# Finer interleaving points and one-at-a-time PSUM bank use in the gated-delta block inverse (`inverse_rest`)

A Trainium2 kernel in Tile, reviewed for correctness before it was run.

## The reference

~~~python
import math
import jax, jax.numpy as jnp
from jax import lax
import numpy as np
D_MODEL = 1024
BATCH = 1
SEQ = 1024
DEPTH = 2
DEC_BATCH = 8
DEC_SEQ = 1
PAST_LEN = 512
PAGE_SIZE = 128
RET_HEADS = 4
RET_DIM = 128
RET_W = RET_HEADS * RET_DIM
ATT_HEADS = 4
ATT_DIM = 128
ATT_W = ATT_HEADS * ATT_DIM
IDX_HEADS = 4
IDX_DIM = 64
TOPK_MAX = 256
Q_BLOCK = 128
RET_CHUNK = 128
GDN_HEADS = 8
GDN_DIM = 128
GDN_W = GDN_HEADS * GDN_DIM
CONV_W = 4
GDN_CHUNK = 64
D_FF = 4 * D_MODEL
ROPE_THETA = 10000.0
KV_ROW = 2 * ATT_DIM + IDX_DIM
EVEN_SPLITS = (RET_W, RET_W, RET_W, RET_W, ATT_W, ATT_DIM, ATT_DIM, IDX_HEADS * IDX_DIM, IDX_DIM, IDX_HEADS)
EVEN_IN = sum(EVEN_SPLITS)
ODD_SPLITS = (3 * GDN_W, GDN_W, GDN_HEADS, GDN_HEADS)
ODD_IN = sum(ODD_SPLITS)
N_EVEN = (DEPTH + 1) // 2
N_ODD = DEPTH // 2
DEEPNORM_ALPHA = (2 * DEPTH) ** 0.25
DEEPNORM_BETA = (8 * DEPTH) ** -0.25
NEG_INF = -1e30
LN_EPS = 1e-5
kernel_name = 'hybrid_retention_dsa_gdn_decoder_step'
def split_cols(a, sizes):
    out, start = [], 0
    for s in sizes:
        out.append(a[..., start:start + s])
        start += s
    return out
def pick_chunk(length, chunk):
    return chunk if length % chunk == 0 else length
def layer_norm(x, g, b):
    xf = x.astype(jnp.float32)
    mu = xf.mean(-1, keepdims=True)
    var = jnp.square(xf - mu).mean(-1, keepdims=True)
    return ((xf - mu) * lax.rsqrt(var + LN_EPS) * g.astype(jnp.float32) + b.astype(jnp.float32)).astype(x.dtype)
def head_norm(x, g):
    xf = x.astype(jnp.float32)
    mu = xf.mean(-1, keepdims=True)
    var = jnp.square(xf - mu).mean(-1, keepdims=True)
    return ((xf - mu) * lax.rsqrt(var + LN_EPS) * g.astype(jnp.float32)).astype(x.dtype)
def rms_norm(x, g):
    xf = x.astype(jnp.float32)
    return xf * lax.rsqrt(jnp.square(xf).mean(-1, keepdims=True) + LN_EPS) * g.astype(jnp.float32)
def l2_norm(x):
    xf = x.astype(jnp.float32)
    return xf * lax.rsqrt(jnp.square(xf).sum(-1, keepdims=True) + 1e-6)
def rope(x, pos):
    d = x.shape[-1]
    inv = ROPE_THETA ** (-jnp.arange(0, d, 2, dtype=jnp.float32) / d)
    ang = pos.astype(jnp.float32)[:, None] * inv[None, :]
    shape = (pos.shape[0],) + (1,) * (x.ndim - 3) + (d // 2,)
    cos, sin = jnp.cos(ang).reshape(shape), jnp.sin(ang).reshape(shape)
    xf = x.astype(jnp.float32)
    x1, x2 = xf[..., : d // 2], xf[..., d // 2:]
    return jnp.concatenate([x1 * cos - x2 * sin, x2 * cos + x1 * sin], -1).astype(x.dtype)
def retention_log_decay():
    return jnp.log(1.0 - 2.0 ** (-5.0 - jnp.arange(RET_HEADS, dtype=jnp.float32)))
def retention_chunked(q, k, v, s0, chunk):
    f32 = jnp.float32
    B, L, H, _ = q.shape
    Dv = v.shape[-1]
    n = L // chunk
    blk = lambda a: jnp.moveaxis(a.astype(f32).reshape(B, n, chunk, H, a.shape[-1]), 1, 0)
    qc, kc, vc = blk(q), blk(k), blk(v)
    lg = retention_log_decay()
    i = jnp.arange(chunk, dtype=f32)
    rel = i[:, None] - i[None, :]
    causal = rel >= 0
    dmat = jnp.where(causal, jnp.exp(lg[:, None, None] * jnp.where(causal, rel, 0.0)), 0.0)
    qdec = jnp.exp(lg[None, :] * (i[:, None] + 1.0))
    kdec = jnp.exp(lg[None, :] * (chunk - 1.0 - i[:, None]))
    cdec = jnp.exp(lg * chunk)
    o_intra = jnp.einsum('nbhij,nbjhe->nbihe', jnp.einsum('nbihd,nbjhd->nbhij', qc, kc) * dmat, vc)
    def step(s, inp):
        qi, ki, vi = inp
        o = jnp.einsum('bihd,bhde->bihe', qi * qdec[None, :, :, None], s)
        s = s * cdec[None, :, None, None] + jnp.einsum('bjhd,bjhe->bhde', ki * kdec[None, :, :, None], vi)
        return s, o
    s, o_inter = lax.scan(step, s0.astype(f32), (qc, kc, vc))
    o = jnp.moveaxis(o_intra + o_inter, 0, 1).reshape(B, L, H, Dv)
    return o, s
def gated_delta_chunked(q, k, v, g, beta, s0, chunk):
    f32 = jnp.float32
    B, L, H, _ = q.shape
    Dv = v.shape[-1]
    n = L // chunk
    blk4 = lambda a: a.astype(f32).reshape(B, n, chunk, H, a.shape[-1]).transpose(1, 0, 3, 2, 4)
    blk3 = lambda a: a.astype(f32).reshape(B, n, chunk, H).transpose(1, 0, 3, 2)
    qc, kc, vc = blk4(q), blk4(k), blk4(v)
    gc = jnp.cumsum(blk3(g), axis=-1)
    bc = blk3(beta)
    i = jnp.arange(chunk)
    tri = i[:, None] >= i[None, :]
    strict = i[:, None] > i[None, :]
    diff = gc[..., :, None] - gc[..., None, :]
    gam = jnp.where(tri, jnp.exp(jnp.where(tri, diff, 0.0)), 0.0)
    kb = kc * bc[..., None]
    m = jnp.where(strict, jnp.einsum('nbhid,nbhjd->nbhij', kb, kc) * gam, 0.0)
    eye = jnp.eye(chunk, dtype=f32)
    t_inv = lax.linalg.triangular_solve(eye + m, jnp.broadcast_to(eye, m.shape), left_side=True, lower=True)
    u = jnp.einsum('nbhij,nbhje->nbhie', t_inv, vc * bc[..., None])
    w = jnp.einsum('nbhij,nbhjd->nbhid', t_inv, kb * jnp.exp(gc)[..., None])
    aqk = jnp.where(tri, jnp.einsum('nbhid,nbhjd->nbhij', qc, kc) * gam, 0.0)
    qg = qc * jnp.exp(gc)[..., None]
    kg = kc * jnp.exp(gc[..., -1:] - gc)[..., None]
    glast = jnp.exp(gc[..., -1])
    def step(s, inp):
        u_i, w_i, qg_i, kg_i, a_i, gl_i = inp
        v_new = u_i - jnp.einsum('bhcd,bhde->bhce', w_i, s)
        o = jnp.einsum('bhcd,bhde->bhce', qg_i, s) + jnp.einsum('bhij,bhje->bhie', a_i, v_new)
        s = s * gl_i[..., None, None] + jnp.einsum('bhcd,bhce->bhde', kg_i, v_new)
        return s, o
    s, o = lax.scan(step, s0.astype(f32), (u, w, qg, kg, aqk, glast))
    return o.transpose(1, 0, 3, 2, 4).reshape(B, L, H, Dv), s
def causal_conv_silu(x, w, buf):
    L = x.shape[1]
    xp = jnp.concatenate([buf.astype(x.dtype), x], axis=1)
    y = sum(xp[:, j:j + L] * w[j] for j in range(CONV_W))
    return jax.nn.silu(y), xp[:, L:]
def dsa_attend(q, qi, wi, qpos, k_all, v_all, ki_all, top_k):
    kpos = jnp.arange(k_all.shape[1])
    causal = kpos[None, :] <= qpos[:, None]
    rel = jax.nn.relu(jnp.einsum('bqhd,bkd->bqhk', qi, ki_all).astype(jnp.float32))
    score = jnp.einsum('bqhk,bqh->bqk', rel, wi.astype(jnp.float32)) * IDX_DIM ** -0.5
    score = jnp.where(causal[None], score, NEG_INF)
    _, idx = lax.top_k(score, top_k)
    valid = idx <= qpos[None, :, None]
    bidx = jnp.arange(k_all.shape[0])[:, None, None]
    k_sel, v_sel = k_all[bidx, idx], v_all[bidx, idx]
    logits = jnp.einsum('bqhd,bqkd->bqhk', q, k_sel).astype(jnp.float32) * ATT_DIM ** -0.5
    prob = jax.nn.softmax(jnp.where(valid[:, :, None, :], logits, NEG_INF), axis=-1)
    return jnp.einsum('bqhk,bqkd->bqhd', prob.astype(v_sel.dtype), v_sel)
def even_mixer(h, pos, kv_past, ret_s0, w_in, w_out, ret_gn, n_q_blocks):
    B, L, _ = h.shape
    rq, rk, rv, rg, aq, ak, av, iq, ik, iw = split_cols(h @ w_in, EVEN_SPLITS)
    rq = rope(rq.reshape(B, L, RET_HEADS, RET_DIM), pos)
    rk = rope(rk.reshape(B, L, RET_HEADS, RET_DIM), pos) * RET_DIM ** -0.5
    rv = rv.reshape(B, L, RET_HEADS, RET_DIM)
    ret_o, ret_s = retention_chunked(rq, rk, rv, ret_s0, pick_chunk(L, RET_CHUNK))
    ret_o = head_norm(ret_o.astype(h.dtype), ret_gn).reshape(B, L, RET_W) * jax.nn.silu(rg)
    aq = rope(aq.reshape(B, L, ATT_HEADS, ATT_DIM), pos)
    ak = rope(ak, pos)
    iq = rope(iq.reshape(B, L, IDX_HEADS, IDX_DIM), pos)
    ik = rope(ik, pos)
    iw = iw * IDX_HEADS ** -0.5
    new_kv = jnp.concatenate([ak, av, ik], -1)
    keys = new_kv if kv_past is None else jnp.concatenate([kv_past.astype(new_kv.dtype), new_kv], 1)
    k_all, v_all, ki_all = split_cols(keys, (ATT_DIM, ATT_DIM, IDX_DIM))
    top_k = min(TOPK_MAX, keys.shape[1] // 4)
    bs = L // n_q_blocks
    blocks = lambda a: jnp.moveaxis(a.reshape((B, n_q_blocks, bs) + a.shape[2:]), 1, 0)
    att = lax.map(lambda a: dsa_attend(a[0], a[1], a[2], a[3], k_all, v_all, ki_all, top_k),
                  (blocks(aq), blocks(iq), blocks(iw), pos.reshape(n_q_blocks, bs)))
    att = jnp.moveaxis(att, 0, 1).reshape(B, L, ATT_W)
    y = jnp.concatenate([ret_o, att], -1) @ w_out
    return y, ret_s, new_kv
def odd_mixer(h, ssm_s0, conv_buf, w_in, w_out, conv_w, a_log, dt_bias, gn):
    B, L, _ = h.shape
    qkv, z, a, b = split_cols(h @ w_in, ODD_SPLITS)
    qkv, new_buf = causal_conv_silu(qkv, conv_w, conv_buf)
    q, k, v = [t.reshape(B, L, GDN_HEADS, GDN_DIM) for t in split_cols(qkv, (GDN_W, GDN_W, GDN_W))]
    q = l2_norm(q) * GDN_DIM ** -0.5
    k = l2_norm(k)
    g = -jnp.exp(a_log.astype(jnp.float32)) * jax.nn.softplus(a.astype(jnp.float32) + dt_bias.astype(jnp.float32))
    beta = jax.nn.sigmoid(b.astype(jnp.float32))
    o, s = gated_delta_chunked(q, k, v, g, beta, ssm_s0, pick_chunk(L, GDN_CHUNK))
    o = rms_norm(o, gn) * jax.nn.silu(z.reshape(B, L, GDN_HEADS, GDN_DIM).astype(jnp.float32))
    y = o.reshape(B, L, GDN_W).astype(h.dtype) @ w_out
    return y, s, new_buf
def run_trunk(x, c, pos, kv_past, ret_s0, ssm_s0, conv_s0, n_q_blocks, p):
    kv_new, ret_new, ssm_new, conv_new = [], [], [], []
    sc = jax.nn.silu(c)
    for l in range(DEPTH):
        mod = (sc @ p['ada_w'][l] + p['ada_b'][l])[:, None, :]
        sh_m, sc_m, gt_m, sh_f, sc_f, gt_f = jnp.split(mod, 6, axis=-1)
        hm = x * (1.0 + sc_m) + sh_m
        if l % 2 == 0:
            i = l // 2
            y, s, kv = even_mixer(hm, pos, kv_past[i], ret_s0[i], p['even_w_in'][i], p['even_w_out'][i],
                                  p['ret_gn'][i], n_q_blocks)
            ret_new.append(s)
            kv_new.append(kv)
        else:
            j = l // 2
            y, s, buf = odd_mixer(hm, ssm_s0[j], conv_s0[j], p['odd_w_in'][j], p['odd_w_out'][j], p['odd_conv'][j],
                                  p['odd_a_log'][j], p['odd_dt_bias'][j], p['odd_gn'][j])
            ssm_new.append(s)
            conv_new.append(buf)
        x = layer_norm(DEEPNORM_ALPHA * x + (1.0 + gt_m) * y, p['ln_g'][l, 0], p['ln_b'][l, 0])
        hf = x * (1.0 + sc_f) + sh_f
        f = jnp.square(jax.nn.relu(hf @ p['mlp_up'][l])) @ p['mlp_down'][l]
        x = layer_norm(DEEPNORM_ALPHA * x + (1.0 + gt_f) * f, p['ln_g'][l, 1], p['ln_b'][l, 1])
    return x, jnp.stack(kv_new), jnp.stack(ret_new), jnp.stack(ssm_new), jnp.stack(conv_new)
def setup_inputs(seed: int = 0) -> dict:
    key = jax.random.key(seed)
    ks = jax.random.split(key, 26)
    f32 = jnp.float32
    n_pages = PAST_LEN // PAGE_SIZE
    n_pool = (DEC_BATCH * n_pages * 5) // 4
    nrm = lambda k, shape, s=1.0: s * jax.random.normal(k, shape, f32)
    perm = jax.random.permutation(ks[5], n_pool)[: DEC_BATCH * n_pages]
    dt = jnp.exp(jax.random.uniform(ks[20], (N_ODD, GDN_HEADS), f32, math.log(1e-3), math.log(1e-1)))
    return {
        'x_prompt': nrm(ks[0], (BATCH, SEQ, D_MODEL)),
        'x_sample': nrm(ks[1], (DEC_BATCH, DEC_SEQ, D_MODEL)),
        'c_prompt': nrm(ks[2], (BATCH, D_MODEL)),
        'c_sample': nrm(ks[3], (DEC_BATCH, D_MODEL)),
        'cache_kv': nrm(ks[4], (N_EVEN, n_pool, PAGE_SIZE, KV_ROW)),
        'page_table': perm.reshape(DEC_BATCH, n_pages).astype(jnp.int32),
        'state_ret': nrm(ks[6], (N_EVEN, DEC_BATCH, RET_HEADS, RET_DIM, RET_DIM), 0.5),
        'state_ssm': nrm(ks[7], (N_ODD, DEC_BATCH, GDN_HEADS, GDN_DIM, GDN_DIM), 0.1),
        'state_conv': nrm(ks[8], (N_ODD, DEC_BATCH, CONV_W - 1, 3 * GDN_W)),
        'ada_w': nrm(ks[9], (DEPTH, D_MODEL, 6 * D_MODEL), 0.2 * D_MODEL ** -0.5),
        'ada_b': nrm(ks[10], (DEPTH, 6 * D_MODEL), 0.02),
        'ln_g': 1.0 + nrm(ks[11], (DEPTH, 2, D_MODEL), 0.02),
        'ln_b': nrm(ks[12], (DEPTH, 2, D_MODEL), 0.02),
        'mlp_up': nrm(ks[13], (DEPTH, D_MODEL, D_FF), D_MODEL ** -0.5),
        'mlp_down': nrm(ks[14], (DEPTH, D_FF, D_MODEL), DEEPNORM_BETA * D_FF ** -0.5),
        'even_w_in': nrm(ks[15], (N_EVEN, D_MODEL, EVEN_IN), D_MODEL ** -0.5),
        'even_w_out': nrm(ks[16], (N_EVEN, RET_W + ATT_W, D_MODEL), DEEPNORM_BETA * (RET_W + ATT_W) ** -0.5),
        'ret_gn': 1.0 + nrm(ks[17], (N_EVEN, RET_HEADS, RET_DIM), 0.02),
        'odd_w_in': nrm(ks[18], (N_ODD, D_MODEL, ODD_IN), D_MODEL ** -0.5),
        'odd_w_out': nrm(ks[23], (N_ODD, GDN_W, D_MODEL), DEEPNORM_BETA * GDN_W ** -0.5),
        'odd_conv': nrm(ks[19], (N_ODD, CONV_W, 3 * GDN_W), CONV_W ** -0.5),
        'odd_a_log': jnp.log(jax.random.uniform(ks[21], (N_ODD, GDN_HEADS), f32, 1.0, 16.0)),
        'odd_dt_bias': dt + jnp.log(-jnp.expm1(-dt)),
        'odd_gn': 1.0 + nrm(ks[22], (N_ODD, GDN_DIM), 0.02),
    }
def reference(x_prompt, x_sample, c_prompt, c_sample, cache_kv, page_table, state_ret, state_ssm, state_conv,
              ada_w, ada_b, ln_g, ln_b, mlp_up, mlp_down, even_w_in, even_w_out, ret_gn,
              odd_w_in, odd_w_out, odd_conv, odd_a_log, odd_dt_bias, odd_gn):
    p = {'ada_w': ada_w, 'ada_b': ada_b, 'ln_g': ln_g, 'ln_b': ln_b, 'mlp_up': mlp_up, 'mlp_down': mlp_down,
         'even_w_in': even_w_in, 'even_w_out': even_w_out, 'ret_gn': ret_gn,
         'odd_w_in': odd_w_in, 'odd_w_out': odd_w_out, 'odd_conv': odd_conv,
         'odd_a_log': odd_a_log, 'odd_dt_bias': odd_dt_bias, 'odd_gn': odd_gn}
    B, T, _ = x_prompt.shape
    Bd, Td, _ = x_sample.shape
    past_len = page_table.shape[1] * cache_kv.shape[2]
    pos_p = jnp.arange(T)
    ret0 = [jnp.zeros((B, RET_HEADS, RET_DIM, RET_DIM), jnp.float32)] * N_EVEN
    ssm0 = [jnp.zeros((B, GDN_HEADS, GDN_DIM, GDN_DIM), jnp.float32)] * N_ODD
    conv0 = [jnp.zeros((B, CONV_W - 1, 3 * GDN_W), x_prompt.dtype)] * N_ODD
    y_prompt, kv_p, ret_p, ssm_p, conv_p = run_trunk(x_prompt, c_prompt, pos_p, [None] * N_EVEN, ret0, ssm0, conv0,
                                                     T // Q_BLOCK, p)
    pos_s = past_len + jnp.arange(Td)
    kv_past = [cache_kv[i][page_table].reshape(Bd, past_len, KV_ROW) for i in range(N_EVEN)]
    y_sample, kv_s, ret_s, ssm_s, conv_s = run_trunk(x_sample, c_sample, pos_s, kv_past,
                                                     [state_ret[i] for i in range(N_EVEN)],
                                                     [state_ssm[j] for j in range(N_ODD)],
                                                     [state_conv[j] for j in range(N_ODD)], 1, p)
    return (y_prompt, y_sample, kv_p, kv_s, ret_p, ret_s, ssm_p, ssm_s, conv_p, conv_s)
_drawn_inputs = setup_inputs
def setup_inputs(seed=0):
    import zlib
    import numpy as np
    out = dict(_drawn_inputs(seed))
    spreads = {}
    factors = {'ret_gn': 8.0, 'odd_gn': 8.0}
    for name, (base, spread) in spreads.items():
        noise = np.random.default_rng([zlib.crc32(name.encode()), seed]).standard_normal(out[name].shape)
        drawn = base * np.exp(spread * noise) if base else spread * noise
        out[name] = __import__('jax').numpy.asarray(drawn.astype(out[name].dtype))
    for name, factor in factors.items():
        out[name] = (out[name] * factor).astype(out[name].dtype)
    return out
~~~

## The kernel before

This version passed the check below.

Parts that the change does not touch are left out, as marked.

~~~python
import numpy as np
import concourse.bass as bass
import concourse.tile as tile
from concourse import mybir
import concourse._compat as _compat
def _quiet(msg, *args, **kwargs):
    pass
_compat.warn_once_per_call_stack = _quiet
_compat.log.warn_once_per_call_stack = _quiet
F32 = mybir.dt.float32
F32R = mybir.dt.float32r
I32 = mybir.dt.int32
AF = mybir.ActivationFunctionType
OP = mybir.AluOpType
AX = mybir.AxisListType
PSUM = bass.MemoryType.PSUM
DRAM = bass.MemoryType.DRAM
D = 1024
NP = 1024
NS = 8
T = NP + NS
CH = 128
NCH = NP // CH
BLK = [(0, 384), (384, 768), (768, T)]
BLK4 = [(0, 256), (256, 512), (512, 768), (768, T)]
HB4 = [(0, 256), (256, 512), (512, 772), (772, T)]
ALPHA = float(4 ** 0.25)
EPS = 1e-5
BIG = 3.0e38
NEG = -float(2 ** 100)
PAST = 512
E_IN = 3140
C_RQ, C_RK, C_RV, C_RG = 0, 512, 1024, 1536
C_AQ, C_AK, C_AV, C_IQ, C_IK = 2048, 2560, 2688, 2816, 3072
QKV = 3072
ISQ = float(128 ** -0.5)
def _constants():
# ... lines 38 to 53 left out
    parts = {
# ... lines 55 to 68 left out
        't0': (i[:, None, None] // 64 * 8 + np.arange(8)[None, :, None]
               == np.arange(16)[None, None, :]).astype(f).reshape(CH, 128),
# ... lines 71 to 81 left out
LGAM = [float(np.log(1.0 - 2.0 ** (-5.0 - h))) for h in range(4)]
class _Ring:
    def __init__(self, pool, n, shape, dt, name):
        self.t = [pool.tile(shape, dt, name=f'{name}{i}') for i in range(n)] if pool else n
# ... lines 86 to 104 left out
class _Step:
# ... lines 106 to 131 left out
    def wload(self, src, k, m):
# ... lines 133 to 135 left out
        with self.tc.high_priority(offset=self.ahead):
            nc.sync.dma_start(r, src.rearrange("(k p) m -> p k m", p=128))
            nc.scalar.copy(hi[:, :k * m], raw[:, :k * m])
            nc.vector.tensor_tensor(lo[:, :k * m], raw[:, :k * m], hi[:, :k * m], op=OP.subtract)
        v = lambda x: x[:, :k * m].rearrange("p (k m) -> p k m", k=k)
        return v(hi), v(lo)
# ... lines 142 to 152 left out
    def dense(self, tiles, blk_major, X=None, ks=range(8), after=None, only=None, ws=None):
        X = X or self.xk
# ... lines 155 to 180 left out
    def work(self, n=1 << 30):
        while n and self.jobs:
            n -= 1
            if next(self.jobs[0], self) is self:
                self.jobs.pop(0)
    def tick(self):
        self.beat += 1
        q = self.lanes[self.beat % 2]
        q = q or self.lanes[1 - self.beat % 2]
        if q and next(q[0], self) is self:
            q.pop(0)
    def finish(self, g):
        for q in self.lanes:
            while g in q:
                if next(q[0], self) is self:
                    q.pop(0)
    def drain(self):
# ... lines 198 to 205 left out
    def rsqrt(self, out, x, n, m, scr=None):
        V = self.nc.vector
        y, t = scr or [self.sm.tile([128, 8], F32, name=k, tag=k, bufs=2)[:n, :m] for k in ('rsi', 'rst')]
# ... lines 209 to 215 left out
    def setup(self, cn):
        nc, a = self.nc, self.a
        self.cst = {}
        self.consts(0, self.cp.tile([128, _CUTS[1]], F32, name='cst'))
# ... lines 220 to 223 left out
        self.scT = self.cp.tile([128, 8, 32], F32, name='scT')
# ... lines 225 to 230 left out
        self.modT = [self.cp.tile([128, 48, 9], F32, name=f'mod{l}') for l in range(2)]
    def vectors(self):
        nc, a = self.nc, self.a
        self.abT = self.cp.tile([128, 2, 48], F32, name='abT')
# ... lines 235 to 247 left out
        self.lnT = self.cp.tile([128, 2, 2, 2, 8], F32, name='lnT')
        nc.vector.tensor_copy(self.lnT.rearrange("p g l s j -> p (g l s j)"), p[:, 128:192])
        self.gnT = self.cp.tile([128, 5], F32, name='gnT')
        nc.vector.tensor_copy(self.gnT, p[:, 192:197])
        self.cwT = self.cp.tile([128, 4, 24], F32, name='cwT')
        nc.vector.tensor_copy(self.cwT.rearrange("p w j -> p (w j)"), p[:, 256:352])
        self.resS = self.cp.tile([128, 8, 8], F32, name='resS')
        self.accS = self.cp.tile([128, 8, 8], F32, name='accS')
        self.outT = self.dr.tile([4, 128, NP], F32, name='outT')
        self.resD = self.dr.tile([128, 8 * NP], F32, name='resD')
        self.hD = self.dr.tile([32, 128, T], F32, name='hD')
# ... lines 259 to 300 left out
    def coefs(self, l_ln, s_ln, l, i):
        nc = self.nc
        hs = self.sm.tile([128, 8, 9], F32, name='HS', tag='HS', bufs=2)
        nc.vector.tensor_scalar(hs, self.mod(l, i + 1), 1.0, None, op0=OP.add)
        if l_ln is None:
            return hs, self.mod(l, i), None, None
        g = self.lnT[:, 0, l_ln, s_ln, :]
        b = self.lnT[:, 1, l_ln, s_ln, :]
        hb = self.sm.tile([128, 8, 9], F32, name='HB', tag='HB', bufs=2)
# ... lines 310 to 313 left out
        ra = self.sm.tile([128, 8], F32, name='RA', tag='RA', bufs=2)
        rb = self.sm.tile([128, 8], F32, name='RB', tag='RB', bufs=2)
# ... lines 316 to 318 left out
    def weave(self, n):
        while n and self.under:
            n -= 1
            if next(self.under[0][1], self) is self:
                self.under.pop(0)
    def settle(self, t=T):
        while self.under and self.under[0][0] < t:
            self.weave(1)
    def res(self, c0, w, x=None):
        x = self.n8 if x is None else x
        p = c0 // 512
        return x[:, 4096 * p:4096 * p + 4096].rearrange("p (k t) -> p k t", k=8)[:, :, c0 - 512 * p:c0 - 512 * p + w]
    def spread(self, c0, w, ns, co, to_dram, ring):
# ... lines 332 to 334 left out
        for ft in range(8):
# ... lines 336 to 338 left out
            r = res[:, ft]
            if ra is None:
                nc.scalar.mul(r, ps[:, :w], ALPHA)
            else:
# ... lines 343 to 345 left out
            nc.scalar.activation(self.XH[:, ft, c0:c0 + w], ps[:, :w], AF.Identity, scale=hs[:, ft, 0:1],
                                 bias=hb[:, ft, 0:1])
            nc.vector.tensor_tensor(self.XL[:, ft, c0:c0 + w], h, self.XH[:, ft, c0:c0 + w], op=OP.subtract)
            yield
        if to_dram:
# ... lines 351 to 357 left out
    def spread_fast(self, p, co, ring):
        nc = self.nc
        V = nc.vector
# ... lines 361 to 365 left out
        for k in range(4):
# ... lines 367 to 379 left out
            b12, b11, b22, b21 = [v0[:, i] for i in range(4)]
            V.tensor_tensor(v1[:, 0], b12, b11, op=OP.subtract)
            V.tensor_tensor(b12, b22, b12, op=OP.subtract)
            V.tensor_tensor(v1[:, 1], b22, v1[:, 0], op=OP.subtract)
            V.tensor_tensor(v1[:, 2], b21, v1[:, 1], op=OP.subtract)
            runs = [(0, 4)] + [r for r in ((4, 7), (4, 5), (5, 7), (4, 6), (6, 7))
                               if r in (((4, 7),), ((4, 5), (5, 7)), ((4, 6), (6, 7)), ((4, 7),))[0 if p else k]]
            for a, b in runs:
# ... lines 388 to 390 left out
                nc.scalar.copy(hi, src)
                V.tensor_tensor(lo, src, hi, op=OP.subtract)
            two = lambda x: x.rearrange("p (a b) t -> p a b t", a=2)[:, :, k]
            nc.sync.dma_start(two(self.res(512 * p, 512, self.resD)), two(res))
            yield
    def spread_samples(self, v, co, fast=False):
        nc = self.nc
        hs, hb, ra, rb = co
        if ra is None:
            nc.vector.tensor_scalar(self.resS, v, ALPHA, None, op0=OP.mult)
        else:
# ... lines 402 to 404 left out
        h = self.sm.tile([128, 8, 8], F32, name='hS', tag='hS', bufs=2)
# ... lines 406 to 408 left out
        if not fast:
            nc.scalar.copy(self.XH[:, :, NP:T], h)
            nc.vector.tensor_tensor(self.XL[:, :, NP:T], h, self.XH[:, :, NP:T], op=OP.subtract)
    def normed(self, b, ring, final):
        nc = self.nc
# ... lines 414 to 416 left out
        for g in (2 * (b % 2),):
            zz = []
            mv = self.sm.tile([128, 2, 2], F32, name='mv', tag='mv', bufs=2)
            rs = self.sm.tile([128, 2], F32, name='rs2', tag='rs2', bufs=2)
            nb = self.sm.tile([128, 2], F32, name='nb2', tag='nb2', bufs=2)
            for j in range(2):
# ... lines 423 to 426 left out
                st = self.sm.tile([128, 2, 6], F32, name='st', tag='st', bufs=3)
# ... lines 428 to 454 left out
    def normed_samples(self, ring, then):
        nc = self.nc
        V = nc.vector
        x = self.resS
        m, v, rs = [self.sm.tile([128, 8], F32, name=n, tag=n, bufs=1) for n in ('nsm', 'nsv', 'nsr')]
        q = self.sm.tile([128, 8, 8], F32, name='nsq', tag='nsq', bufs=1)
# ... lines 461 to 465 left out
        V.tensor_scalar(m, m, 1.0 / D, None, op0=OP.mult)
        V.tensor_tensor(x, x, e(m), op=OP.subtract)
        V.tensor_tensor(q, x, x, op=OP.mult)
        yield
# ... lines 470 to 529 left out
    def gates(self, l, i):
        g = self.sm.tile([128, 8, 9], F32, name='G1', tag='G1', bufs=2)
# ... lines 532 to 550 left out
    def out_proj(self, w, l, after):
# ... lines 552 to 559 left out
        X = lambda k: self.xk(k)
# ... lines 561 to 566 left out
    def up_pass(self, src, j, halves, c4s, banks, steps=0, act=False):
        nc = self.nc
        V = nc.vector
# ... lines 570 to 578 left out
        c4 = [[x[:, w * i:w * i + w] for i in range(4)] for x, w in zip(c4s, wd)]
        sub = lambda o, x, y: V.tensor_tensor(o, x, y, op=OP.subtract)
        def product(a, c, bank, start, ev):
            t = self.r_a()
# ... lines 583 to 599 left out
        X, Y, Q = range(3)
# ... lines 601 to 609 left out
        def ev5(c, o):
            nc.scalar.copy(c[2], o)
            q = banks[0 if c is c4[0] else 1][Q][:, :o.shape[1]]
            add(c[2], q, c[2])
        product(a11, 4, X, False, ev5)
# ... lines 615 to 617 left out
        def ev4(c, o):
            i = 0 if c is c4[0] else 1
            p, w = halves[i], wd[i]
            add(c[3], o, c[3])
# ... lines 622 to 630 left out
    def mlp(self, l):
        nc = self.nc
        up, down = self.a['mlp_up'][l], self.a['mlp_down'][l]
        W, N = self.W, self.N
        g = self.gates(l, 5)
        B = self.bank
# ... lines 637 to 640 left out
        G = 8
# ... lines 642 to 668 left out
        def stage(ck, pl):
            for i in range(4):
                x = st()
                nc.sync.dma_start(x, self.hD[4 * ck + i])
                nc.scalar.copy(pl[i], x)
                nc.vector.tensor_tensor(pl[4 + i], x, pl[i], op=OP.subtract)
                yield
        first = stage(*order[0])
# ... lines 677 to 682 left out
        for n, (ck, pl) in enumerate(order):
            X = lambda k: (pl[k], pl[4 + k])
# ... lines 685 to 728 left out
    def arena(self, cp):
        self.W, self.N = [None] * 10, [None] * 14
        self.renew(self.W, range(10))
        n8 = cp.tile([128, 8 * NP + 8], F32, name='N0')
        self.N[:8] = [n8[:, NP * i:NP * i + NP] for i in range(7)] + [n8[:, 7 * NP:8 * NP + 8]]
        self.renew(self.N, range(8, 14))
        self.M = cp.tile([128, 576], F32, name='M')
        self.n8 = n8[:, :8 * NP]
    def renew(self, x, slots, dt=F32):
        for i in slots:
            n = ([1056] * 7 + [1059] * 2 + [T], [0] * 8 + [T, T, T, 1040, 1040, T])[x is self.N][i]
            name = 'WN'[x is self.N] + str(i)
            x[i] = self.cp.tile([128, n], dt, name=name, tag=name)
    def resid_back(self, ks=range(8)):
        for k in ks:
            self.nc.sync.dma_start(self.n8[:, NP * k:NP * k + NP], self.resD[:, NP * k:NP * k + NP])
    def fast_tiles(self):
        W, N = self.W, self.N
# ... lines 747 to 749 left out
    def run(self, stop=None):
        nc, tc, a = self.nc, self.tc, self.a
        with tc.tile_pool(name='cp', bufs=1) as self.cp, tc.tile_pool(name='sm', bufs=2) as self.sm, \
                tc.tile_pool(name='wp', bufs=1) as self.wp, \
                tc.tile_pool(name='dr', bufs=1, space=DRAM) as self.dr, \
                tc.tile_pool(name='ps', bufs=1, space=PSUM) as self.ps:
            self.bank = [self.ps.tile([128, 512], F32, name=f'bank{i}') for i in range(8)]
# ... lines 757 to 760 left out
            self.XH, self.XL = [self.cp.tile([128, 8, T], F32R, name=n) for n in ('XH', 'XL')]
            self.arena(self.cp)
            W, N = self.W, self.N
# ... lines 764 to 801 left out
    def rope(self, raw, tabs, half, out, sw=None):
        nc = self.nc
        sw = self.r_raw() if sw is None else sw
        for p in range(0, raw.shape[0], 2 * half):
            nc.sync.dma_start(sw[p:p + half], raw[p + half:p + 2 * half])
# ... lines 807 to 810 left out
    def natural(self, src, out, tag, scale=None, rows=128):
        nc = self.nc
        for g in range(2):
# ... lines 814 to 819 left out
            i = p[:, :4 * rows].rearrange("p (j r) -> p j r", j=4)
            if scale is None:
                nc.scalar.copy(o, i)
            else:
                nc.scalar.mul(o, i, scale)
    def sample_rows(self, src, out, tag, rows=128, scale=None):
        nc = self.nc
        p = self.side(tag)
        nc.tensor.transpose(p[:8, :rows], src[:rows, NP:T], self.ident[:rows, :rows])
        if scale is None:
            nc.vector.tensor_copy(out, p[:8, :rows])
        else:
            nc.vector.tensor_scalar(out, p[:8, :rows], scale, None, op0=OP.mult)
    def even(self):
        nc, tc, a = self.nc, self.tc, self.a
        w = a['even_w_in'][0]
        W, N = self.W, self.N
        mis = _Carve(self.M)
        S = {4: N[0][:, 0:640], 2: N[0][:, 640:1024], 3: N[7][:, 0:512], 5: N[2][:, :768], 6: N[3][:, :896],
             7: N[4][:, :1024]}
        SS = N[7][:32, 512:1025]
        aqS, akS, avS = mis(128, 8, 4), mis(128, 8), mis(128, 8)
        dd = [self.dr.tile(list(x), F32, name=n) for n, x in (('aqD', (4, 128, T)), ('akD', (128, T)),
# ... lines 843 to 845 left out
    def even_proj(self, mis, w, S, SS, aqS, akS, avS, aqD, akD, vD):
# ... lines 847 to 849 left out
        W, N = self.W, self.N
# ... lines 851 to 1069 left out
    def row_norm(self, x, n, m, pre):
        nc = self.nc
        st = self.sm.tile([128, 4, 6], F32, name='st4', tag='st4', bufs=2)
        mv = self.sm.tile([128, 4, 2], F32, name='mv4', tag='mv4', bufs=2)
        sc = self.sm.tile([128, 4], F32, name='sc4', tag='sc4', bufs=2)
        nb = self.sm.tile([128, 4], F32, name='nb4', tag='nb4', bufs=2)
# ... lines 1076 to 1078 left out
        var = mv[:n, :m, 1]
        if pre is not None:
            nc.vector.tensor_scalar(var, var, pre, pre, op0=OP.mult, op1=OP.mult)
        nc.vector.tensor_scalar(var, var, EPS, None, op0=OP.add)
        self.rsqrt(sc[:n, :m], var, n, m)
        if pre is not None:
            nc.vector.tensor_scalar(sc[:n, :m], sc[:n, :m], pre, None, op0=OP.mult)
        nc.vector.scalar_tensor_tensor(nb[:n, :m], mv[:n, :m, 0], -1.0, sc[:n, :m], op0=OP.mult, op1=OP.mult)
# ... lines 1087 to 1090 left out
    def parts8(self, p, dst, lo):
        nc = self.nc
        nc.scalar.copy(dst[:72], p[:72])
        x = slice(lo, lo + 8)
        nc.vector.tensor_tensor(dst[x], p[x], dst[x], op=OP.subtract)
    def outer8(self, r, k, u, tag):
        nc = self.nc
# ... lines 1098 to 1135 left out
    def ret_samples_out(self, n, qS, kS, vS, gS, oS):
# ... lines 1137 to 1156 left out
        nc.scalar.copy(self.XH[x], gS)
        nc.vector.tensor_tensor(self.XL[x], gS, self.XH[x], op=OP.subtract)
    def search_init(self, mis, S, SS, junk):
        nc = self.nc
# ... lines 1161 to 1231 left out
    def mask_bias(self, S, col, kq, t):
        V = self.nc.vector
        rows, n = S.shape
        T_ = self.sel[2].bitcast(F32)[:rows, col:col + 1]
        g, sums = [self.sm.tile([128, 1], F32, name=x, tag=x, bufs=2)[:rows] for x in ('gk', 'gs')]
# ... lines 1237 to 1252 left out
    def gather_pages(self, ptab):
# ... lines 1254 to 1256 left out
        self.pages = [self.dr.tile([4, 128, 320], F32, name=f'pages{b}') for b in range(8)]
# ... lines 1258 to 1269 left out
    def new_key(self, q, k, out, tag):
# ... lines 1271 to 1273 left out
        t = self.sm.tile([32, 8], F32, name='nk', tag='nk', bufs=2)
        nc.vector.tensor_tensor(t, p[:32, 0:8], self.c('wm')[:32], op=OP.mult)
        nc.vector.tensor_reduce(out, t, axis=AX.X, op=OP.add)
    def sample_scores(self, ep, iqT, ikT, iwn, SS, slots, scr):
# ... lines 1278 to 1280 left out
        iwD = self.dr.tile([8, 4], F32, name='iwD')
# ... lines 1282 to 1287 left out
        R = scr[:32, 0:513]
# ... lines 1289 to 1308 left out
    def attention(self, smo, tiles, S, SS, aqD, akD, vD, aqS, akS, avS):
# ... lines 1310 to 1315 left out
        L, PT = _ring(l0, l1, l2), _ring(p0[:, :T], p1, p2, b1[:, :T])
# ... lines 1317 to 1320 left out
        for r in range(8):
# ... lines 1322 to 1326 left out
            sm = self.sm.tile([128, 4], F32, name='sum', tag='sum', bufs=3)
            for h in range(4):
                l = L()
                mx = self.sm.tile([128, 2], F32, name='mx', tag='mx', bufs=4)
# ... lines 1331 to 1359 left out
            nc.scalar.copy(self.XH[x], v4(p))
            nc.vector.tensor_tensor(self.XL[x], v4(p), self.XH[x], op=OP.subtract)
            if r < 4:
                t = PT()[:, :NP]
                nc.gpsimd.dma_start(t, self.outT[r])
                nc.scalar.copy(self.XH[:, r, :NP], t)
                nc.vector.tensor_tensor(self.XL[:, r, :NP], t, self.XH[:, r, :NP], op=OP.subtract)
        for _ in smp:
            pass
    def sample_attention(self, SS, aqS, akS, avS):
# ... lines 1370 to 1373 left out
        L = z_[:32, 256:769]
# ... lines 1375 to 1392 left out
        mx = self.sm.tile([128, 2], F32, name='mxS', tag='mxS', bufs=1)
# ... lines 1394 to 1423 left out
        nc.scalar.copy(self.XH[x], o)
        nc.vector.tensor_tensor(self.XL[x], o, self.XH[x], op=OP.subtract)
    def odd(self):
        nc, tc, a = self.nc, self.tc, self.a
        w = a['odd_w_in'][0]
        self.banks(d=2, x=4, c=1, o=1)
        for t in ('tn', 'iv', 'm', 't2'):
            self.rings[t] = self.rings['x']
        self.ahead, self.urgent = 100, 6000
        W, N = self.W, self.N
        CY = 1056
# ... lines 1435 to 1446 left out
        TT, Pt2 = TP[0:64], TP
        Up, Pt, Tp, NM = [s2(128, 8, 32) for _ in range(4)]
        tmp = N[12][:, 256:384].rearrange("p (a b) -> p a b", a=8)
        r_S, r_W, r_R, r_cc = [_ring(*[s3(*x) for _ in range(n)]) for n, x in
# ... lines 1451 to 1455 left out
        nbD = [self.dr.tile([8, 4, 32, 32], F32, name=f'nbD{i}') for i in range(2)]
        ubD = [self.dr.tile([8, 4, 32, 32], F32, name=f'ubD{i}') for i in range(2)]
        onD = self.dr.tile([8, 128, NP], F32, name='onD')
# ... lines 1459 to 1499 left out
        sm8 = lambda n: self.sm.tile([128, 8], F32, name=n, tag=n, bufs=2)
# ... lines 1501 to 1510 left out
        nc.vector.memset(TT, 0.0)
        nc.vector.memset(Up, 0.0)
        for x in ubD:
            nc.gpsimd.dma_start(x.rearrange("a b c d -> (a b c d)").rearrange("(p n) -> p n", p=128),
                                Up.rearrange("p a b -> p (a b)"))
        def head(h, kT, qT, vT, cc, x, before):
            gch, ekg, bh = [gt[n][:, h] for n in ('gc', 'ekg', 'beta')]
# ... lines 1518 to 1534 left out
            for c in range(8):
                y = slice(128 * c, 128 * c + 128)
                nc.vector.scalar_tensor_tensor(E[:, y], U[:, y], gch[:, c:c + 1], self.c('em'), op0=OP.subtract,
                                               op1=OP.min)
            nc.scalar.activation(E, E, AF.Exp)
# ... lines 1540 to 1553 left out
            for g in range(2):
# ... lines 1555 to 1560 left out
                yield
            while before is not None and 'inv' not in before:
                yield
            yield from self.inverse_blocks(c4(E), Nb, Tb, Up, Tp, tmp, NM, nbD[h % 2], ubD[h % 2])
            for g in range(2):
                squares(turned(qT, g), ssq[:, 4 * g:4 * g + 4], junk2)
# ... lines 1567 to 1587 left out
        def chain(h, x):
# ... lines 1589 to 1591 left out
            egl = gt['egl'][:, h]
            yield from self.inverse_rest(c4(E), c4(U), Up, Tp, NM, Pt, Pt2, TT)
            x['inv'] = True
            S = None
            def normed(g):
                so = self.sm.tile([128, 4], F32, name='sso', tag='sso', bufs=2)
# ... lines 1598 to 1611 left out
            for c in range(8):
# ... lines 1613 to 1616 left out
                R = vr[:, y]
                if S is not None:
                    p = self.side('c')
                    nc.tensor.matmul(p[:, 0:128], kT[:, y], S, start=True, stop=True)
                    R = r_R()
# ... lines 1622 to 1627 left out
                o = po[:, 128 * j:128 * j + 128]
                if S is not None:
                    nc.tensor.matmul(o, qT[:, y], S, start=True, stop=False)
                V_ = r_W()
# ... lines 1632 to 1637 left out
                with tc.high_priority(offset=self.urgent):
                    if S is None:
                        nc.vector.tensor_copy(Sn, p[:, 0:128])
                    else:
                        nc.vector.scalar_tensor_tensor(Sn, S, egl[:, c:c + 1], p[:, 0:128], op0=OP.mult, op1=OP.add)
                nc.tensor.matmul(o, A[:, y], V_, start=S is None, stop=True)
                S = Sn
                if j == 3:
# ... lines 1646 to 1673 left out
        zS = self.sm.tile([128, 8, 8], F32, name='zS', tag='hS', bufs=2)
# ... lines 1675 to 1704 left out
        for b0, b1 in BLK:
            b1 = min(b1, NP)
            for k, o in enumerate(os_):
                nc.scalar.copy(self.XH[:, k, b0:b1], o[:, b0:b1])
                nc.vector.tensor_tensor(self.XL[:, k, b0:b1], o[:, b0:b1], self.XH[:, k, b0:b1], op=OP.subtract)
        x = zS.rearrange("p b h -> p h b")
        nc.scalar.copy(self.XH[:, :, NP:T], x)
        nc.vector.tensor_tensor(self.XL[:, :, NP:T], x, self.XH[:, :, NP:T], op=OP.subtract)
    def conv_history(self, hiT, raw):
        nc = self.nc
# ... lines 1715 to 1721 left out
            nc.vector.tensor_copy(hiT[:, 8 * g:8 * g + 8], p[:, 0:192].rearrange("p (j k) -> p j k", j=8))
    def gdn_gates(self, mis, raw, scr, sB):
        nc, a = self.nc, self.a
        p = self.side('tn')
        for c in range(9):
            n = 128 if c < 8 else 8
            nc.tensor.transpose(p[:n, 16 * c:16 * c + 16], raw[:16, 128 * c:128 * c + n], self.ident[:16, :16])
        x, b = scr(128, 8, 9), scr(128, 8, 9)
        nc.vector.memset(x, 0.0)
        nc.vector.memset(b, 0.0)
        for y, o in ((x, 0), (b, 8)):
            nc.vector.tensor_copy(y[:, :, 0:8], p[:, 0:128].rearrange("p (c k) -> p k c", k=16)[:, o:o + 8])
            nc.vector.tensor_copy(y[:8, :, 8], p[:8, 128 + o:136 + o])
        dtb, al = scr(128, 8), scr(128, 8)
        for y, src in ((dtb, a['odd_dt_bias']), (al, a['odd_a_log'])):
            nc.gpsimd.dma_start(y, bass.AP(tensor=src.tensor, offset=src.offset, ap=[[0, 128], [1, 8]]))
        e9 = lambda y: y.rearrange("p (h o) -> p h o", o=1).broadcast_to([128, 8, 9])
        nc.scalar.activation(al, al, AF.Exp)
        V = nc.vector
        V.tensor_tensor(x, x, e9(dtb), op=OP.add)
        e, z, z2, acc = [scr(128, 8, 9) for _ in range(4)]
        V.scalar_tensor_tensor(e, x, -1.0, x, op0=OP.mult, op1=OP.max)
        nc.scalar.activation(e, e, AF.Exp, scale=-1.0)
        V.tensor_scalar(z, e, 2.0, None, op0=OP.add)
        V.reciprocal(z, z)
        V.tensor_tensor(z, z, e, op=OP.mult)
        V.tensor_tensor(z2, z, z, op=OP.mult)
        V.tensor_scalar(acc, z2, 1.0 / 19, None, op0=OP.mult)
        for k in range(8, 0, -1):
            V.scalar_tensor_tensor(acc, acc, 1.0 / (2 * k + 1), z2, op0=OP.add, op1=OP.mult)
        V.scalar_tensor_tensor(acc, acc, 1.0, z, op0=OP.add, op1=OP.mult)
        V.tensor_scalar(x, x, 0.0, None, op0=OP.max)
        V.scalar_tensor_tensor(x, acc, 2.0, x, op0=OP.mult, op1=OP.add)
        V.scalar_tensor_tensor(x, x, -1.0, e9(al), op0=OP.mult, op1=OP.mult)
        V.tensor_scalar(b, b, -1.0, 80.0, op0=OP.mult, op1=OP.min)
        nc.scalar.activation(b, b, AF.Exp)
        V.tensor_scalar(b, b, 1.0, None, op0=OP.add)
        V.reciprocal(b, b)
        g = scr(128, 8, 8)
        V.tensor_copy(g, x[:, :, 0:8])
        f = lambda y: y.rearrange("p h c -> p (h c)")
        gc, egc, negc, ekg, egl, beta = [mis(128, 8, 8) for _ in range(6)]
        V.tensor_copy(beta, b[:, :, 0:8])
        p = self.side('tn')
        nc.tensor.matmul(p[:, 0:64], self.c('tu'), f(g), start=True, stop=True)
        V.tensor_copy(f(gc), p[:, 0:64])
        p = self.side('tn')
        nc.tensor.matmul(p[:, 0:64], self.c('one'), f(g), start=True, stop=True)
        V.tensor_tensor(f(ekg), p[:, 0:64], f(gc), op=OP.subtract)
        nc.scalar.activation(f(egl), p[:, 0:64], AF.Exp)
        nc.scalar.activation(ekg, ekg, AF.Exp)
        nc.scalar.activation(egc, gc, AF.Exp)
        V.tensor_scalar(negc, egc, -1.0, None, op0=OP.mult)
        gr = scr(64, 128)
        p = self.side('tn')
        nc.tensor.transpose(p[:64, 0:128], f(gc), self.ident)
        V.tensor_copy(gr, p[:64, 0:128])
        gcD = self.dr.tile([64, 128], F32, name='gcD')
        nc.gpsimd.dma_start(gcD, gr)
        sD = self.dr.tile([2, 64], F32, name='gsD')
        gs8 = scr(8, 2, 8)
        nc.scalar.activation(gs8[:, 0], x[:8, :, 8], AF.Exp)
        V.tensor_copy(gs8[:, 1], b[:8, :, 8])
        nc.gpsimd.dma_start(sD.rearrange("k (b h) -> b k h", b=8), gs8)
        nc.gpsimd.dma_start(sB.rearrange("p k n -> p (k n)"), bass.AP(tensor=sD.tensor, offset=sD.offset, ap=[[0, 128], [1, 128]]))
        return dict(gc=gc, egc=egc, negc=negc, ekg=ekg, egl=egl, beta=beta, gcD=gcD, sB=sB)
    def inverse_blocks(self, N, Nb, Tb, Up, Tp, tmp, NM, nbD, ubD):
        nc = self.nc
        V = nc.vector
        dram = lambda t, o, ap: bass.AP(tensor=t.tensor, offset=t.offset + o, ap=ap)
        for q in range(4):
            x = slice(32 * q, 32 * q + 32)
            nc.sync.dma_start(dram(nbD, 1024 * q, [[32, 32], [4096, 8], [1, 32]]), N[x, :, x])
        for b in range(2):
            for hf in range(2):
                o = 64 * hf + 32 * b
                nc.sync.dma_start(Nb[o:o + 32, 0:496], dram(nbD, 528 * b, [[1024, 32], [1, 496]]))
        nc.sync.dma_start(NM, dram(nbD, 0, [[1024, 4], [32, 32], [4096, 8], [1, 32]]))
        nc.gpsimd.tensor_tensor(NM, NM, self.c('oq').rearrange("p (o r) -> p o r", o=1).broadcast_to([128, 8, 32]),
                                op=OP.mult)
        V.memset(bass.AP(tensor=Nb.tensor, offset=Nb.offset, ap=[Nb.ap[0], [33, 16]]), -1.0)
        n3 = Nb.rearrange("p (m r) -> p m r", r=32)
        V.tensor_copy(Tb.rearrange("p a b -> p (a b)"), self.c('t0'))
        for r in range(1, 16):
            n = r + 1
            V.tensor_tensor(tmp[:, :, 0:n], Tb[:, :, 0:n],
                            n3[:, 0:n, r:r + 1].rearrange("p m o -> p o m").broadcast_to([128, 8, n]), op=OP.mult)
            V.tensor_reduce(Tb[:, :, r:r + 1], tmp[:, :, 0:n], axis=AX.X, op=OP.add, negate=True)
            if r % 5 == 0:
                yield
        for b in range(2):
            for hf in range(2):
                o = 64 * hf + 32 * b
                nc.sync.dma_start(dram(ubD, 528 * b + 256 * hf, [[1024, 32], [32, 8], [1, 16]]), Tb[o:o + 32])
        nc.sync.dma_start(Up, dram(ubD, 0, [[1024, 4], [32, 32], [4096, 8], [1, 32]]))
        V.transpose(Tp.rearrange("p a b -> p (a b)"), Up.rearrange("p a b -> p (a b)"))
    def inverse_rest(self, N, U, Up, Tp, NM, Pt, Pt2, TT):
        nc = self.nc
        V = nc.vector
        f = lambda y: y.rearrange("p a b -> p (a b)")
        ps = [self.side('iv'), self.side('iv')]
        for p, l, r in ((ps[0], NM, Tp), (ps[1], Pt, Up)):
            for q in range(4):
                x = slice(32 * q, 32 * q + 32)
                for c in range(8):
                    nc.tensor.matmul(p[x, 32 * c:32 * c + 32], l[x, c], r[x, c], start=True, stop=True)
            if p is ps[0]:
                nc.scalar.copy(f(Pt), p[:, 0:256])
                yield
        V.tensor_tensor(f(Up), f(Up), ps[1][:, 0:256], op=OP.subtract)
        V.transpose(f(Tp), f(Up))
        for q in range(2):
            x = slice(32 * q, 32 * q + 32)
            nc.scalar.copy(TT[x, :, x], Tp[x])
        for q in range(3, -1, -1):
            x = slice(32 * q, 32 * q + 32)
            nc.gpsimd.tensor_copy(U[x, :, x], Up[x])
        yield
        p = self.side('iv')
        v32 = lambda y: y[:, 0:256].rearrange("p (c m) -> p c m", c=8)
        for i in (0, 2):
            x, y = slice(32 * i, 32 * i + 32), slice(32 * i + 32, 32 * i + 64)
            for c in range(8):
                nc.tensor.matmul(p[y, 32 * c:32 * c + 32], N[x, c, y], Tp[x, c], start=True, stop=True)
        for i in (0, 2):
            y = slice(32 * i + 32, 32 * i + 64)
            with self.tc.high_priority(offset=100):
                nc.scalar.copy(Pt[y], v32(p)[y])
        yield
        p = self.side('iv')
        for i in (0, 2):
            x, y = slice(32 * i, 32 * i + 32), slice(32 * i + 32, 32 * i + 64)
            for c in range(8):
                nc.tensor.matmul(p[x, 32 * c:32 * c + 32], Pt[y, c], Up[y, c], start=True, stop=True)
        x, y = slice(0, 32), slice(32, 64)
        for c in range(8):
            nc.tensor.matmul(p[y, 32 * c:32 * c + 32], Up[y, c], Pt[y, c], start=True, stop=True)
        for i in (0, 2):
            x, y = slice(32 * i, 32 * i + 32), slice(32 * i + 32, 32 * i + 64)
            nc.scalar.mul(U[x, :, y], v32(p)[x], -1.0)
        nc.scalar.mul(TT[32:64, :, 0:32], v32(p)[32:64], -1.0)
        yield
        p = self.side('iv')
        lo, hi = slice(0, 64), slice(64, 128)
        v64 = lambda y: y.rearrange("p (c m) -> p c m", c=8)
        for c in range(8):
            nc.tensor.matmul(p[hi, 64 * c:64 * c + 64], N[lo, c, hi], TT[:, c], start=True, stop=True)
        nc.scalar.copy(Pt2[hi], v64(p)[hi])
        yield
        p = self.side('iv')
        for c in range(8):
            nc.tensor.matmul(p[lo, 64 * c:64 * c + 64], Pt2[hi, c], U[hi, c, hi], start=True, stop=True)
        nc.scalar.mul(U[lo, :, hi], v64(p)[lo], -1.0)
        yield
    def gdn_samples(self, gt, qS, kS, vS, states, vms, scr, scr2):
        nc, a = self.nc, self.a
        V = nc.vector
        f = lambda x: x.rearrange("p b h -> p (b h)")
        r_s = _ring(*states)
        hs = lambda x: x.rearrange("p (b h) -> p b h", h=8)
        pr = scr(128, 3, 64)
        sq = scr(128, 64), scr(128, 64)
        kq = scr(128, 64, 2)
        oS, vn = scr2(128, 8, 8), scr2(128, 8, 8)
        ku = [(scr2(128, 96), scr2(128, 96)) for _ in range(2)]
        V.tensor_tensor(pr[:, 0], f(kS), f(kS), op=OP.mult)
        V.tensor_tensor(pr[:, 1], f(qS), f(qS), op=OP.mult)
        V.tensor_tensor(pr[:, 2], f(qS), f(kS), op=OP.mult)
        p = self.side('m')
        nc.tensor.matmul(p[:, 0:192], self.c('one'), pr.rearrange("p k n -> p (k n)"), start=True, stop=True)
        V.tensor_scalar(pr[:, 0:2].rearrange("p k n -> p (k n)"), p[:, 0:128], 1e-6, None, op0=OP.add)
        V.tensor_copy(pr[:, 2], p[:, 128:192])
        for i in range(2):
            self.rsqrt(pr[:, i], pr[:, i], 128, 64, sq)
        V.tensor_scalar(pr[:, 1], pr[:, 1], ISQ, None, op0=OP.mult)
        V.tensor_tensor(f(kS), f(kS), pr[:, 0], op=OP.mult)
        V.tensor_tensor(f(qS), f(qS), pr[:, 1], op=OP.mult)
        V.tensor_tensor(pr[:, 2], pr[:, 2], pr[:, 0], op=OP.mult)
        V.tensor_tensor(pr[:, 2], pr[:, 2], pr[:, 1], op=OP.mult)
        V.tensor_copy(kq[:, :, 0], f(kS))
        V.tensor_copy(kq[:, :, 1], f(qS))
        for x in ku:
            V.memset(x[0], 0.0)
            V.memset(x[1], 0.0)
        eg, be = gt['sB'][:, 0], gt['sB'][:, 1]
        def load(h):
            s0 = r_s()
            nc.gpsimd.dma_start(s0.rearrange("p (b e) -> p b e", b=8), a['state_ssm'][0, :, h].rearrange("b d e -> d b e"))
            return s0
        st = [load(h) for h in range(3)]
        yield
        for h in range(8):
            s3 = st[h].rearrange("p (b e) -> p b e", b=8)
            p = self.side('m')
            for b in range(8):
                nc.tensor.matmul(p[:, 2 * b:2 * b + 2], s3[:, b], kq[:, 8 * b + h], start=True, stop=True)
                if b == 3:
                    yield
            r = p[:, 0:16].rearrange("p (b k) -> p b k", k=2)
            egh, beh = hs(eg)[:, :, h], hs(be)[:, :, h]
            u = vn[:, :, h]
            V.tensor_tensor(u, r[:, :, 0], egh, op=OP.mult)
            V.tensor_tensor(u, vS[:, :, h], u, op=OP.subtract)
            V.tensor_tensor(u, u, beh, op=OP.mult)
            o = oS[:, :, h]
            V.tensor_tensor(o, r[:, :, 1], egh, op=OP.mult)
            x = self.sm.tile([128, 8], F32, name='sx', tag='sx', bufs=2)
            V.tensor_tensor(x, hs(pr[:, 2])[:, :, h], u, op=OP.mult)
            V.tensor_tensor(o, o, x, op=OP.add)
            k96, u96 = ku[h % 2]
            self.thrice(kS[:, :, h], k96)
            self.thrice(u, u96)
            yield
            p = self.side('tn')
            nc.tensor.transpose(p[:96, 0:128], k96, self.ident)
            nc.tensor.transpose(p[:96, 128:256], u96, self.ident)
            parts = self.outer8(vms[h % 2], p[:96, 0:128], p[:96, 128:256], 'x')
            next(parts)
            yield
            for g, p in parts:
                for j in range(4):
                    b = 4 * g + j
                    V.scalar_tensor_tensor(s3[:, b], s3[:, b], eg[:, 8 * b + h:8 * b + h + 1],
                                           p[:, 128 * j:128 * j + 128], op0=OP.mult, op1=OP.add)
            nc.gpsimd.dma_start(a['ssm_sample'][0, :, h].rearrange("b d e -> d b e"), s3)
            if h + 3 < 8:
                st.append(load(h + 3))
            yield
        p = self.side('tn')
        nc.tensor.transpose(p[:64, 0:128], f(oS), self.ident)
        so = self.sm.tile([64, 1], F32, name='soS', tag='soS', bufs=1)
        n = pr.rearrange("p k n -> p (k n)")[:64, 0:128]
        nc.scalar.activation(n, p[:64, 0:128], AF.Square, accum_out=so)
        V.tensor_scalar(so, so, 1.0 / 128, EPS, op0=OP.mult, op1=OP.add)
        self.rsqrt(so, so, 64, 1)
# ... lines 1957 to 1960 left out
_OUTS = [('y_prompt', (1, NP, D)), ('y_sample', (NS, 1, D)), ('kv_prompt', (1, 1, NP, 320)),
# ... lines 1962 to 1964 left out
def kernel(x_prompt, x_sample, c_prompt, c_sample, cache_kv, page_table, state_ret, state_ssm, state_conv,
# ... lines 1966 to 1975 left out
    for k, v in ins.items():
        arrays[f"in_{k}_dram"] = v
        a[k] = nc.dram_tensor(f"in_{k}_dram", v.shape, mybir.dt.from_np(v.dtype), kind="ExternalInput").ap()
    for i, (k, s) in enumerate(_OUTS):
        a[k] = nc.dram_tensor(f"out_{i}_dram", s, F32, kind="ExternalOutput").ap()
# ... lines 1981 to 1985 left out
~~~

## The change

`inverse_rest` finishes the block triangular inverse of a GDN head as a generator that runs in turns with the next head's preparation and with the dense projection. The change asks for each `iv` bank only when its product starts, instead of taking two up front. It adds a yield halfway through each of the four 32x32 matmul batches, so that the tensor engine gets these small matmuls in shorter bursts with other work between them. The arithmetic stays as it was.

~~~diff
--- before.py
+++ after.py
@@ -1818,18 +1818,20 @@
     def inverse_rest(self, N, U, Up, Tp, NM, Pt, Pt2, TT):
         nc = self.nc
         V = nc.vector
         f = lambda y: y.rearrange("p a b -> p (a b)")
-        ps = [self.side('iv'), self.side('iv')]
-        for p, l, r in ((ps[0], NM, Tp), (ps[1], Pt, Up)):
+        for l, r in ((NM, Tp), (Pt, Up)):
+            p = self.side('iv')
             for q in range(4):
                 x = slice(32 * q, 32 * q + 32)
                 for c in range(8):
                     nc.tensor.matmul(p[x, 32 * c:32 * c + 32], l[x, c], r[x, c], start=True, stop=True)
-            if p is ps[0]:
+                if q == 1:
+                    yield
+            if l is NM:
                 nc.scalar.copy(f(Pt), p[:, 0:256])
                 yield
-        V.tensor_tensor(f(Up), f(Up), ps[1][:, 0:256], op=OP.subtract)
+        V.tensor_tensor(f(Up), f(Up), p[:, 0:256], op=OP.subtract)
         V.transpose(f(Tp), f(Up))
         for q in range(2):
             x = slice(32 * q, 32 * q + 32)
             nc.scalar.copy(TT[x, :, x], Tp[x])
@@ -1842,8 +1844,10 @@
         for i in (0, 2):
             x, y = slice(32 * i, 32 * i + 32), slice(32 * i + 32, 32 * i + 64)
             for c in range(8):
                 nc.tensor.matmul(p[y, 32 * c:32 * c + 32], N[x, c, y], Tp[x, c], start=True, stop=True)
+            if i == 0:
+                yield
         for i in (0, 2):
             y = slice(32 * i + 32, 32 * i + 64)
             with self.tc.high_priority(offset=100):
                 nc.scalar.copy(Pt[y], v32(p)[y])
@@ -1852,8 +1856,10 @@
         for i in (0, 2):
             x, y = slice(32 * i, 32 * i + 32), slice(32 * i + 32, 32 * i + 64)
             for c in range(8):
                 nc.tensor.matmul(p[x, 32 * c:32 * c + 32], Pt[y, c], Up[y, c], start=True, stop=True)
+            if i == 0:
+                yield
         x, y = slice(0, 32), slice(32, 64)
         for c in range(8):
             nc.tensor.matmul(p[y, 32 * c:32 * c + 32], Up[y, c], Pt[y, c], start=True, stop=True)
         for i in (0, 2):
~~~

## The check

The check is the build for the chip, then a run in the instruction-level simulator with its race detector on. The run must end, and the outputs must be finite and agree with the reference within bounds. The ways it can end:

A. it passes
B. a data race: two accesses to the same memory (SBUF, PSUM or DRAM) that nothing orders, a PSUM bank conflict among them
C. a semaphore race: a wait that different increments can meet, or an increment or clear that is not ordered with a wait and can change what the wait sees
D. deadlock or hang: instructions wait on each other for ever, whether the build finds the cycle, the simulator stops, or the run times out
E. NaN or inf turns up in an output or on the way
F. wrong values: finite, but they differ from the reference by more than the check allows
G. a read of memory that was never written or still holds another tile's data, or an access out of bounds
H. the build refuses the kernel: no space, an operand or instruction that the hardware rules do not allow, or a check of the builder such as low-precision accumulation
I. the chip stops the program with an error

## The review, before the run

**Bank held across a yield (highest risk).** `self.banks(d=2, x=4, c=1, o=1)` with `self.rings[t] = self.rings['x']` puts `tn`, `iv`, `m` and `t2` on one rotation of four persistent banks. Being persistent, a bank is never refused to a second user. Tile would order the accesses, but a second user could overwrite live data.

Before the change, `ps[1]` was held over a yield while still empty. Now a half-written bank crosses a yield in four places: two at `if q == 1: yield` and two at `if i == 0: yield`. Damage needs four more takes from the ring before the generator resumes.

- `tick` advances one lane by one step and alternates the lanes, so normally one foreign step falls between two chain steps.
- The visible foreign steps are small. `gdn_samples` takes one `m` bank, then one `tn` bank, then the `outer8` banks, apparently one per group of four samples. The `for g in range(2)` loops in `head` look like one bank per step. Two or three takes leave the held bank alone.
- Dense work appears to use `d`. The chain's recurrence uses `c` and `o`, apart from hidden lines.
- `gdn_samples` already holds a half-written bank over `if b == 3: yield` in the passing version. The reverse hold is no worse now: a chain step takes at most one `iv` bank where the first step used to take two.

**`finish` while a chain is suspended.** `finish(g)` runs one lane repeatedly. If it ran a head through many steps while the chain sat at a new yield, the bank could be lost. The next head, however, stops at `while before is not None and 'inv' not in before: yield` until the chain sets `x['inv']`. Such a call would spin for ever in the builder if the head reached that loop first. The old code has the same exposure. The new code adds four chain steps before `inv`, roughly 6 to 10. Finishing heads and chains in order avoids the spin, but the calls are not shown. This is the place that deserves the least trust.

**Shared scratch.** `Up`, `Tp`, `NM`, `Nb`, `Tb` and `tmp` are rewritten by the next head only in `inverse_blocks`, after the `inv` wait. `x['inv'] = True` still follows the whole `yield from self.inverse_rest(...)`. `Pt`, `Pt2` and `TT` are written in `inverse_rest`. The single `c` and `o` banks imply that chains run one after another. The new yields open no window on these buffers.

**Control flow.** `l is NM` is true only on the first trip, since `Up, Pt, Tp, NM` are four separate objects. After the loop, `p` is the second product's bank, as `ps[1]` was. `Pt` is copied before the second product reads it. `x` and `y` are local and reassigned each trip, so a suspension cannot change them.

**PSUM contents.** All four quadrants of columns 0 to 255 are written before `p[:, 0:256]` is read. Every matmul here has `start=True, stop=True`, so no accumulation spans a yield. By the Trainium skill's "PSUM — Partial Sum Buffer" page, a start clears bits but not data, so the second half leaves the first half intact. In the third batch, quadrants 0 and 2 and then 1 are written, and only those are read.

**Races and semaphores.** There are no manual semaphores. Tile tracks the bank tiles and orders the copy or subtract after both halves. No bank is read while another engine writes it unordered.

**Slots and build rules.** No new tile, tag, dtype or operand shape appears. `inverse_rest` takes no `sm` tile, so it adds no slot request of its own.

**Numerics.** The same products, copies and subtractions run on the same operands.

The remaining doubt is a hidden head step that takes four ring banks, or a `finish` call that relied on the old step count. The visible code points to neither.

A 0.76, B 0.02, C 0.01, D 0.06, E 0.01, F 0.11, G 0.01, H 0.01, I 0.01

Forecast: A

## The result

The version passed the check. It also gave the right result on a Trainium2 chip.

## An earlier try

An earlier version of this change produced NaN or inf:

~~~text
NonfiniteError: dt.float32@N8_14183_set+512:[[1032, 128], [1, 128]]_acted has 3271 nonfinite elements, 19.964599609375%
~~~

From that version to this one:

~~~diff
--- before.py
+++ after.py
@@ -1813,30 +1813,30 @@
             for hf in range(2):
                 o = 64 * hf + 32 * b
                 nc.sync.dma_start(dram(ubD, 528 * b + 256 * hf, [[1024, 32], [32, 8], [1, 16]]), Tb[o:o + 32])
         nc.sync.dma_start(Up, dram(ubD, 0, [[1024, 4], [32, 32], [4096, 8], [1, 32]]))
         V.transpose(Tp.rearrange("p a b -> p (a b)"), Up.rearrange("p a b -> p (a b)"))
     def inverse_rest(self, N, U, Up, Tp, NM, Pt, Pt2, TT):
         nc = self.nc
         V = nc.vector
         f = lambda y: y.rearrange("p a b -> p (a b)")
-        ps = [self.side('iv'), self.side('iv')]
-        for p, l, r in ((ps[0], NM, Tp), (ps[1], Pt, Up)):
+        for l, r in ((NM, Tp), (Pt, Up)):
+            p = self.side('iv')
             for q in range(4):
                 x = slice(32 * q, 32 * q + 32)
                 for c in range(8):
                     nc.tensor.matmul(p[x, 32 * c:32 * c + 32], l[x, c], r[x, c], start=True, stop=True)
-                if q < 3:
+                if q == 1:
                     yield
-            if p is ps[0]:
+            if l is NM:
                 nc.scalar.copy(f(Pt), p[:, 0:256])
                 yield
-        V.tensor_tensor(f(Up), f(Up), ps[1][:, 0:256], op=OP.subtract)
+        V.tensor_tensor(f(Up), f(Up), p[:, 0:256], op=OP.subtract)
         V.transpose(f(Tp), f(Up))
         for q in range(2):
             x = slice(32 * q, 32 * q + 32)
             nc.scalar.copy(TT[x, :, x], Tp[x])
         for q in range(3, -1, -1):
             x = slice(32 * q, 32 * q + 32)
             nc.gpsimd.tensor_copy(U[x, :, x], Up[x])
         yield
         p = self.side('iv')
@@ -1851,19 +1851,20 @@
             y = slice(32 * i + 32, 32 * i + 64)
             with self.tc.high_priority(offset=100):
                 nc.scalar.copy(Pt[y], v32(p)[y])
         yield
         p = self.side('iv')
         for i in (0, 2):
             x, y = slice(32 * i, 32 * i + 32), slice(32 * i + 32, 32 * i + 64)
             for c in range(8):
                 nc.tensor.matmul(p[x, 32 * c:32 * c + 32], Pt[y, c], Up[y, c], start=True, stop=True)
-            yield
+            if i == 0:
+                yield
         x, y = slice(0, 32), slice(32, 64)
         for c in range(8):
             nc.tensor.matmul(p[y, 32 * c:32 * c + 32], Up[y, c], Pt[y, c], start=True, stop=True)
         for i in (0, 2):
             x, y = slice(32 * i, 32 * i + 32), slice(32 * i + 32, 32 * i + 64)
             nc.scalar.mul(U[x, :, y], v32(p)[x], -1.0)
         nc.scalar.mul(TT[32:64, :, 0:32], v32(p)[32:64], -1.0)
         yield
         p = self.side('iv')
~~~

## Which parts matter

Each of these was run through the same check:

- the change without its part at lines 1822 to 1823 (from `ps = [self.side('iv'), self.side('iv')]`) of the kernel before: passed the check
- the change without its part at lines 1846 to 1846 (from `for i in (0, 2):`) of the kernel before: passed the check

## Why

**What is at risk.** `iv`, `tn`, `m` and `t2` share the four `x` banks through `self.rings[t] = self.rings['x']`. The banks are made once in `self.bank = [...]`, so a new take never gets a fresh slot. If the ring rotates in order (`_Ring`'s body is left out), take n + 4 returns the bank of take n. A result is at risk unless it is read before the fourth later take.

**The new version.** `p = self.side('iv')` now stands inside the product loop. Each product's bank crosses one yield, at `if q == 1:`, and is then read by `nc.scalar.copy(f(Pt), p[:, 0:256])` or by the subtract into `Up`. The second and third batches likewise cross one yield, at `if i == 0:`. While the lanes alternate, one step of the other lane fits in each gap, and that step alone would need four takes to reach the held bank. A step inside `inverse_rest` takes at most one bank.

**The earlier try.** It took both banks first and yielded at `if q < 3:`. The first bank crossed three yields before its copy, and `ps[1]` was already one of the four takes that follow it. Three foreign takes, one per gap, would therefore land on the first bank while it held three finished quadrants. `ps[1]` crossed 3 + 1 + 3 = 7 yields, and four foreign takes would reach it. The third batch's bank crossed two.

Tile orders accesses to one persistent tile, so such a reuse is no race and no unwritten read. It can put another product's values into `Pt` or `Up`. That fits the failure, which was reported as nonfinite values and not as a race. The message names a 128 by 128 region of `N8`. Its row step of 1032 agrees with `T` for `N[8]` in `renew`, and 3271 of 16384 elements is the stated percentage. What `N8` held there is not shown.

**What the part runs decide.** With `ps = [...]` restored and the `q == 1` yields kept, the check passed. There the first bank crosses one yield and needs three foreign takes; `ps[1]` crosses three yields and needs four. Taking both banks first is therefore not the fault by itself. The late take widens the margin but was not needed at this yield count. Without the second batch's yield the check also passed, so that yield is a scheduling choice.

**Other orderings.** `x['inv'] = True` still follows the whole `yield from self.inverse_rest(...)`. The next head waits on `'inv' not in before` ahead of `inverse_blocks`, so `Up`, `Tp` and `NM` are not rewritten early. The yields of `inverse_rest` ahead of `inv` grew from 6 to 10, and the build still ended.

Every matmul here has `start=True, stop=True`. The skill's PSUM page says that a start clears bits and not data, so the second half of a batch leaves the first half's results in place. `l is NM` is true only on the first trip, and after the loop `p` is the second product's bank.

**Not settled.** The earlier try differed in several ways at once: both banks taken first together with `q < 3`, and an extra yield after the third batch's second half, which together make 15 yields ahead of `inv` in place of 10. Neither of these alone, nor `q < 3` with the late take, is run. The takes made by foreign steps cannot all be counted, since `outer8`, parts of `head` and the lane set-up are left out. How wrong values became nonfinite is not shown either.

## On a chip

For this version the chip run is reported and was right. Bank choice is fixed when the Python generators run, and every matmul in `inverse_rest` starts its own group, so by the code neither engine timing nor old PSUM bits can change which bank is used or what is added. Whether the shorter bursts save time on the chip is not shown.

## The review in hindsight

The forecast was right. The deciding step was "Damage needs four more takes from the ring before the generator resumes", set against one foreign step per gap. The earlier try is consistent with the same count: a first bank that the third foreign take reaches, held over three yields. The step count to `inv`, "roughly 6 to 10", is exact as a count of the yields in `inverse_rest`.

One argument was weak. "The single `c` and `o` banks imply that chains run one after another" is not proved by what is printed: interleaved generators can share a single persistent bank if no result is held in it over a yield, and the yields of the chain's chunk loop are left out. The better line was already quoted in the review: the next head waits for `inv` before `inverse_blocks`. That protects `Pt`, `Pt2` and `TT` provided a chain starts only after its own head has ended, and that start order is not visible.

The 0.11 on wrong values named the likely danger, a ring bank reused while held. In the earlier try the trouble came out as NaN or inf, which the review put at 0.01, so the same suspicion deserved some weight under E as well.

## What to carry to other kernels

When a yield is added to a generator that shares a rotating set of persistent PSUM banks, count for each bank the yields between its take and its last read, and the takes that other generators, or the code that drives them, can make in those gaps. A second bank taken at once uses up one place of the first bank's room. Do not rely on the race detector for this: the earlier try here surfaced as nonfinite values. More yields can also lengthen a wait on a flag set at the generator's end, so recount those steps too.
